# A change to a kernel

A Trainium2 kernel in raw Bass. Each change is traced through the code before it is run; then its result is given, and at the end why.

## The inputs

From the reference program:

~~~python
D_MODEL = 1024
BATCH = 1
SEQ = 1024
DEPTH = 1
CHUNK = 64
NORM_EPS = 1e-6
HG_HEADS = 4
HG_DK = 128
HG_DV = 128
HG_KEY = HG_HEADS * HG_DK
HG_VAL = HG_HEADS * HG_DV
GLA_HEADS = 4
GLA_DK = 64
GLA_DV = 128
GLA_KEY = GLA_HEADS * GLA_DK
GLA_VAL = GLA_HEADS * GLA_DV
GLA_RANK = 16
GLA_TAU = 16.0
ML_HEADS = 4
ML_DK = 64
ML_DV = 128
ML_KEY = ML_HEADS * ML_DK
ML_VAL = ML_HEADS * ML_DV
CONV_K = 4
D_MIX = HG_VAL + GLA_VAL + ML_VAL
SEGMENTS = (
    ("hg_q", HG_KEY), ("hg_f", HG_KEY), ("hg_i", HG_VAL), ("hg_z", HG_VAL),
    ("gla_q", GLA_KEY), ("gla_k", GLA_KEY), ("gla_v", GLA_VAL), ("gla_a", GLA_RANK), ("gla_z", GLA_VAL),
    ("ml_q", ML_KEY), ("ml_k", ML_KEY), ("ml_v", ML_VAL), ("ml_i", ML_HEADS), ("ml_f", ML_HEADS),
    ("ml_o", ML_VAL), ("ml_z", ML_VAL),
)
N_IN = (3 * HG_KEY + HG_VAL) - HG_KEY + HG_VAL + (2 * GLA_KEY + 2 * GLA_VAL + GLA_RANK) + (2 * ML_KEY + 3 * ML_VAL + 2 * ML_HEADS)
_first_inputs = first_inputs
RET_HEADS = 4
def setup_inputs(seed=0):
    out = dict(first_inputs(seed))
    for name, value in second_inputs(seed + 1).items():
        if name != "x":
            out[name + "_2"] = value
    for name, value in third_inputs(seed + 2).items():
        if name != "x":
            out[name + "_3"] = value
    return out
def setup_inputs(seed=0):
    import zlib
    import numpy as np
    out = dict(_drawn_inputs(seed))
    spreads = {}
    factors = {}
    for name, (base, spread) in spreads.items():
        noise = np.random.default_rng([zlib.crc32(name.encode()), seed]).standard_normal(out[name].shape)
        drawn = base * np.exp(spread * noise) if base else spread * noise
        out[name] = jnp.asarray(drawn.astype(out[name].dtype))
    for name, factor in factors.items():
        out[name] = (out[name] * factor).astype(out[name].dtype)
    return out
~~~

## The kernel

This version passes the check below. Parts that the changes do not touch are left out, as marked.

~~~python
from contextlib import ExitStack
import numpy as np
import concourse.bass as bass
from concourse import mybir
from concourse.alu_op_type import AluOpType as ALU
ACT = mybir.ActivationFunctionType
F32 = mybir.dt.float32
F32R = mybir.dt.float32r
U32 = mybir.dt.uint32
P = 128
T = 1024
D = 1024
KD = D // P
C = 128
NCH = T // C
NORM_EPS = 1e-6
# ... lines 17 to 19 left out
    at, out = 0, {}
# ... lines 21 to 25 left out
    def __init__(self, eng, sem, base=0):
        self.eng, self.sem, self.base, self.k = eng, sem, base, 0
# ... lines 28 to 40 left out
def flat(ap):
    return ap.rearrange("p a t -> p (a t)")
def chunks(ap, n=NCH):
    return ap.rearrange("p (c t) -> p c t", c=n)
class Stage:
# ... lines 46 to 55 left out
        Stage.cleared = []
        Stage.ended = Stage.ended + self.sems
    def sb(self, name, shape, dt=F32):
        return self.ctx.enter_context(self.nc.sbuf_tensor(f"{self.name}_{name}", shape, dt, side=self.side))
    def sem(self, name):
        self.sems.append(self.nc.alloc_semaphore(f"{self.name}_{name}"))
        return self.sems[-1]
    def block(self):
        block = self.ctx.enter_context(self.nc.Block())
        @block.gpsimd
        def _(pool):
            for s in Stage.ended:
                pool.sem_clear(s)
            Stage.cleared, Stage.ended = Stage.cleared + Stage.ended, []
        return block
class Core:
    pass
def pair(core, n):
    return core.ps[:, n * T:(n + 1) * T]
class TokenScales:
    def __init__(self, core, st, g1, g2, x, parked, park):
        self.core, self.g1, self.g2, self.x, self.parked, self.park = core, g1, g2, x, parked, park
        self.acc, self.sq = st.sb("acc", [P, 2, T]), st.sb("sq", [P, 2, T])
        self.last, self.var = st.sb("last", [P, 2]), st.sb("var", [P, 2, NCH])
        self.sums = pair(core, 2)[:, 0:2 * NCH].rearrange("p (n c) -> p n c", n=2)
        self.rest = pair(core, 2)[:, 512:512 + 2 * NCH].rearrange("p (c n) -> p c n", n=2)
        self.gains_step, self.squared, self.summed, self.totalled, self.var_step, self.var_ready, self.rooted = (
            st.sem(n) for n in ("gains_step", "squared", "summed", "totalled", "var_step", "var_ready", "rooted"))
# ... lines 84 to 88 left out
    def gains(self, dve):
        core = self.core
# ... lines 91 to 96 left out
    def square(self, act, e, added):
        act.wait_ge(added, e + 1)
        if e >= 3:
            act.wait_ge(self.summed, e - 1)
        dst = self.sq[:, e % 2, :] if e else self.acc[:, 0, :]
        act.activation(dst, self.x[:, e, :], ACT.Square).then_inc(self.squared, 1)
    def sum(self, dve, e):
        g, sq, acc = self.core.gains[:, 0, e:e + 1], self.sq[:, e % 2, :], self.acc
# ... lines 105 to 112 left out
    def add_up(self, pe):
        pe.wait_ge(self.summed, KD - 1)
# ... lines 115 to 118 left out
        ins.then_inc(self.totalled, 1)
        pe.wait_ge(self.squared, KD)
        for c in range(NCH):
            ins = pe.matmul(self.rest[:, c, :], self.sq[:, (KD - 1) % 2, c * C:c * C + C], self.last[:, :],
                            start=True, stop=True)
        ins.then_inc(self.totalled, 1)
    def root(self, act):
        act.wait_ge(self.var_ready, 1)
        act.activation(self.var[:, :, :], self.var[:, :, :], ACT.Sqrt).then_inc(self.rooted, 1)
    def invert(self, dve):
        var, step = self.var, Chain(dve, self.var_step)
        dve.wait_ge(self.totalled, 1)
        step(dve.tensor_copy(var[:, :, :], self.sums))
        dve.wait_ge(self.totalled, 2)
        step(dve.scalar_tensor_tensor(var[:, 0, :], var[:, 0, :], NORM_EPS, self.rest[:, :, 0], ALU.add, ALU.add))
        step(dve.scalar_tensor_tensor(var[:, 1, :], var[:, 0, :], NORM_EPS, var[:, 1, :], ALU.mult, ALU.add))
# ... lines 135 to 141 stand in the diff
        spread_ready, spread_done, normed, rounded, even_cut, odd_cut, side_loaded = (st.sem(n) for n in (
            "spread_ready", "spread_done", "normed", "rounded", "even_cut", "odd_cut", "side_loaded"))
        scale = pair(core, 1)
        cut = (even_cut, odd_cut)
        def cut_h(eng, k):
            eng.wait_ge(rounded, k + 1)
            eng.tensor_tensor(halves[1][:, k, :], h[:, k % ring, :], halves[0][:, k, :], ALU.subtract).then_inc(cut[k % 2], 1)
# ... lines 149 to 155 stand in the diff
            for k in range(KD if park is not None else 0):
# ... lines 157 to 169 stand in the diff
            for half in range(2):
# ... lines 171 to 177 stand in the diff
                act.wait_ge(normed, k + 1)
                act.activation(halves[0][:, k, :], h[:, k % ring, :], ACT.Copy).then_inc(rounded, 1)
        @block.vector
        def _(dve):
            spread_tokens(dve, diag[:, :, :], core.ident[:, :], core.scales[:, 1, :]).then_inc(spread_ready, 1)
            dve.wait_ge(spread_done, 1)
# ... lines 184 to 190 stand in the diff
class Residual:
    def __init__(self, core, st, x, gain):
        self.core, self.x, self.gain, self.diag, self.scale = core, x, gain, st.sb("diag", [P, NCH, C]), pair(core, 2)
        self.spread_ready, self.spread_done = st.sem("spread_ready"), st.sem("spread_done")
    def spread(self, dve):
        spread_tokens(dve, self.diag[:, :, :], self.core.ident[:, :], self.core.scales[:, 0, :]).then_inc(self.spread_ready, 1)
    def multiply(self, pe):
        pe.wait_ge(self.spread_ready, 1)
        for half in range(2):
            ins = pe.matmul(self.scale[:, half * 512:half * 512 + 512], self.core.ones[:, :],
                            flat(self.diag[:, half * NCH // 2:(half + 1) * NCH // 2, :]), start=True, stop=True)
        ins.then_inc(self.spread_done, 1)
    def apply(self, dve, k):
        if k == 0:
            dve.wait_ge(self.spread_done, 1)
        x = self.x[:, k, :]
        dve.scalar_tensor_tensor(x, x, self.core.col(self.gain, k), self.scale, ALU.mult, ALU.mult)
def places(dram, n, first=0):
    return [(dram, first + i, n) for i in range(n)]
def load_input(core, x_dram):
    nc = core.nc
    ring = 4
    with Stage(nc, "ldx") as st:
        xin, squares = st.sb("xin", [P, ring, D]), st.sb("squares", [P, D])
        sums = st.sb("sums", [P, NCH])
        loaded = [st.sem(f"x_loaded{s}") for s in range(ring)]
        turned, kept, cleared, squared, rooted = (st.sem(n) for n in ("turned", "kept", "cleared", "squared", "rooted"))
        block = st.block()
        @block.sync
        def _(sp):
            for c in range(NCH):
                if c >= ring:
                    sp.wait_ge(turned, c + 1 - ring)
                    sp.wait_ge(squared, c + 1 - ring)
                sp.dma_start(xin[:, c % ring, :], x_dram[c * P:(c + 1) * P, :]).then_inc(loaded[c % ring], 16)
        @block.tensor
        def _(pe):
            for c in range(NCH):
                pe.wait_ge(loaded[c % ring], 16 * (c // ring + 1))
                if c >= ring:
                    pe.wait_ge(kept, c + 1 - ring)
                for k in range(KD):
                    ins = pe.transpose(pair(core, c % ring)[:, k * P:(k + 1) * P],
                                       xin[:, c % ring, k * P:(k + 1) * P], core.ident[:, :])
                ins.then_inc(turned, 1)
        @block.scalar
        def _(act):
            act.wait_ge(cleared, 1)
            for c in range(NCH):
                act.wait_ge(loaded[c % ring], 16 * (c // ring + 1))
                if c:
                    act.wait_ge(squared, c)
                act.activation(squares[:, :], xin[:, c % ring, :], ACT.Square, accum_out=sums[:, c:c + 1]).then_inc(squared, 1)
            act.wait_ge(squared, NCH)
            act.activation(sums[:, :], sums[:, :], ACT.Sqrt, scale=1.0 / D, bias=core.const(NORM_EPS)).then_inc(rooted, 1)
        @block.vector
        def _(dve):
            dve.memset(sums[:, :], 0.0).then_inc(cleared, 1)
            dve.tensor_copy(core.gains[:, 1, :], core.cols[:, core.index["norm_w"]:core.index["norm_w"] + KD])
            for c in range(NCH):
                dve.wait_ge(turned, c + 1)
                dve.tensor_copy(core.xT[:, :, c * C:(c + 1) * C], chunks(pair(core, c % ring))).then_inc(kept, 1)
            dve.wait_ge(rooted, 1)
# ... lines 254 to 331 stand in the diff
        self.wt, self.y_hi, self.y_lo = wt, y_hi, y_lo
        self.w = st.sb("w", [P, self.RING, D])
        self.w_hi, self.w_lo = (st.sb(n, [P, self.RING, D], F32R) for n in ("w_hi", "w_lo"))
        self.loaded = [st.sem(f"w_loaded{s}") for s in range(self.RING)]
        self.rounded, self.cut, self.done, self.passed = (st.sem(n) for n in ("w_rounded", "w_cut", "w_done", "w_passed"))
    def load(self, sp, k, u=0, per=0):
        fixed = isinstance(u, int)
        if not fixed or k >= self.RING:
            sp.wait_ge(self.cut, u * per + (k + 1 - self.RING))
        at = (u * per + k) * P if fixed else sp.snap(u * (per * P) + k * P)
        src = self.wt[at:at + P, :] if fixed else self.wt[bass.ds(at, P), :]
        sp.dma_start(self.w[:, k % self.RING, :], src).then_inc(self.loaded[k % self.RING], 16)
    def cut_tile(self, pool, k, u=0, per=0):
        s = k % self.RING
        w, hi, lo = self.w[:, s, :], self.w_hi[:, s, :], self.w_lo[:, s, :]
        if not isinstance(u, int) or k >= self.RING:
            pool.wait_ge(self.done, u * (4 * per) + 4 * (k + 1 - self.RING))
        wait_alone(pool, self.loaded[s], u * (16 * per // self.RING) + 16 * (k // self.RING + 1), self.passed)
        pool.tensor_copy(hi, w).then_inc(self.rounded, 1)
        pool.wait_ge(self.rounded, u * per + (k + 1))
        pool.tensor_tensor(lo, w, hi, ALU.subtract).then_inc(self.cut, 1)
# ... lines 353 to 369 left out
    def passes(self, s, halves, nk=KD, part=0):
        y_hi, y_lo = halves
        for half in range(2):
# ... lines 373 to 379 left out
    def multiply_part(self, pe, out, k, part, halves, y_cut=None):
        nk = KD // 2
        for n, (half, ky, t, w, y, start, stop) in enumerate(self.passes(k % self.RING, halves, nk, part)):
# ... lines 383 to 390 left out
        for n, (part, (half, _, t, w, y, start, stop)) in enumerate(todo):
# ... lines 392 to 400 left out
    def multiply(self, pe, out, k, u=0, per=0, begin=0, end=48, free=None, y_cut=None, halves=None):
        for n, (half, ky, t, w, y, start, stop) in enumerate(self.passes(k % self.RING, halves or (self.y_hi, self.y_lo))):
# ... lines 403 to 417 left out
class Fill:
    def __init__(self, core, st, stream, pair_n, base, before, kinds, places, ring=2):
        self.core, self.stream, self.out, self.slots = core, stream, pair(core, pair_n), 2 * ring
        self.n, self.first, self.per = len(kinds), base + before, before + len(kinds)
        self.kinds, self.places = kinds, places
        self.sb = st.sb("fill_out", [P, 2 * ring, 512])
# ... lines 424 to 434 left out
    def keep(self, act, u, n):
        i, half, s = n // 2, n % 2, n % self.slots
        (func, bias), (park, first, stride) = self.kinds[i], self.places[i]
# ... lines 438 to 442 left out
        at = act.snap(u * (stride * P) + first * P)
        act.wait_ge(self.kept, u * (2 * self.n) + (n + 3))
        act.dma_start(park[bass.ds(at, P), t], self.sb[:, s, :]).then_inc(self.stored[s], 16)
# ... lines 446 to 451 left out
def joined_projection(core, name, stream, base, halves, gates, first, others, dst, back, gain):
    with Stage(core.nc, name) as st:
        sg, first_other, second_other = (st.sb(n, [P, 2, T]) for n in ("sg", "rw", "sb"))
        loaded = [st.sem("loaded0"), st.sem("loaded1")]
        added, gated, g_ready, joined, back_loaded = (st.sem(n) for n in ("added", "gated", "g_ready", "joined", "back_loaded"))
        residual = Residual(core, st, back[0], gain)
        block = st.block()
        @block.sync
        def _(sp):
            for e in range(KD):
                s = e % 2
                if e >= 2:
                    sp.wait_ge(added, e - 1)
# ... lines 465 to 482 stand in the diff
                if e == 1:
                    residual.multiply(pe)
        @block.scalar
        def _(act):
            for e in range(KD):
                act.wait_ge(loaded[e % 2], 48 * (e // 2) + 48)
                act.activation(sg[:, e % 2, :], sg[:, e % 2, :], ACT.Sigmoid).then_inc(g_ready, 1)
# ... lines 490 to 506 left out
def store_output(core, src, out_dram):
    ring = 4
    with Stage(core.nc, "out") as st:
# ... lines 510 to 513 left out
        block = st.block()
        def scale(c):
# ... lines 516 to 521 left out
        def _(pe):
            for c in range(NCH):
                if c >= ring:
                    pe.wait_ge(scaled[c % 2], (c - ring) // 2 + 1)
                for k in range(KD):
                    ins = pe.transpose(pair(core, c % ring)[:, k * P:(k + 1) * P],
                                       src[:, k, c * C:(c + 1) * C], core.ident[:, :])
                ins.then_inc(turned, 1)
        @block.vector
        def _(dve):
            for c in range(0, NCH, 2):
                wait(dve, c)
                dve.tensor_scalar(rows[:, c % ring, :], pair(core, c % ring), scale(c), None, ALU.mult).then_inc(scaled[0], 1)
        @block.scalar
        def _(act):
            for c in range(1, NCH, 2):
                wait(act, c)
                act.activation(rows[:, c % ring, :], pair(core, c % ring), ACT.Copy, scale=scale(c)).then_inc(scaled[1], 1)
        @block.sync
        def _(sp):
            for c in range(NCH):
                sp.wait_ge(scaled[c % 2], c // 2 + 1)
                sp.dma_start(out_dram[c * P:(c + 1) * P, :], rows[:, c % ring, :]).then_inc(stored[c % ring], 16)
            for s in range(ring):
                sp.wait_ge(stored[s], 16 * (NCH // ring))
# ... lines 547 to 568 left out
class Gates:
    H = 4
    def __init__(self, core, st, stream, w_a2, gl, rows_dram, room, scratch):
        self.core, self.stream, self.w_a2, self.gl, self.rows_dram = core, stream, w_a2, gl, rows_dram
        H = self.H
# ... lines 574 to 583 left out
    def load(self, sp):
        sp.dma_start(self.wa2[64:80, :], self.w_a2).then_inc(self.a2_loaded, 16)
    def multiply(self, pe):
        pe.wait_ge(self.a2_loaded, 16)
        pe.wait_ge(self.a_kept, 1)
        pe.wait_ge(self.read, 1)
        for n in range(2):
            for half in range(2):
                t = slice(half * 512, half * 512 + 512)
                ins = pe.matmul(self.out[n][:, t], self.wa2[64:80, n * P:n * P + P], self.aT[:, t], start=True, stop=True)
            ins.then_inc(self.logit_done, 1)
    def activate(self, act):
        core, step = self.core, Chain(act, self.act_step)
# ... lines 597 to 599 left out
        step(act.activation(self.mag, self.mag, ACT.Exp, scale=-1.0))
        act.activation(self.mag, self.mag, ACT.Ln, bias=1.0).then_inc(self.softened, 1)
# ... lines 602 to 609 left out
        act.activation(self.m, self.m, ACT.Exp, scale=-1.0)
# ... lines 611 to 615 left out
    def combine(self, dve, freed):
        core, gl, H = self.core, self.gl, self.H
# ... lines 618 to 625 left out
        for n in range(2):
            dve.wait_ge(self.logit_done, n + 1)
            bias = core.col("gla_b_a2", n)
# ... lines 629 to 650 left out
def hg_branch(core, stream, d, gl, level_mask, fill_kinds, fill_places, parts, y, room):
    units, order = 4, ["f", "q", "v", "z"]
    nt, NE, base = len(order), LEVELS + 1, 1
# ... lines 654 to 657 left out
    with Stage(core.nc, "hg") as st:
# ... lines 659 to 664 left out
        ktok, sq, vT = qs[:, 0, :], qs[:, 1, :], att
# ... lines 666 to 669 left out
        A, B = [pair(core, 0), pair(core, 1)], pair(core, 2)
# ... lines 671 to 673 left out
        block = st.block()
# ... lines 675 to 677 left out
        def _(sp):
            gates.load(sp)
            sp.dma_start(flat(level_mask), d["c_level_mask"]).then_inc(S["mask_loaded"], 16)
            stream.load(sp, 2)
            stream.load_units(sp, base, per, units)
        @block.gpsimd
        def _(pool):
            stream.cut_units(pool, base, per, units)
# ... lines 686 to 747 left out
            act.sem_inc(S["rooted"], 1)
# ... lines 749 to 786 left out
        def _(dve):
# ... lines 788 to 801 left out
            def keep(n, u):
                wait_alone(dve, S["level_done"], u * (LEVELS + 1) + (n + 1), S["passed"])
                src, dst = chunks(A[n % 2]), chunks(att[:, :])
# ... lines 805 to 854 left out
def gla_branch(core, stream, base, source, gl, level_mask, fill_kinds, fill_places, parts, y):
    units, nsub, NE = 2, 2, LEVELS + 1
# ... lines 857 to 859 left out
    with Stage(core.nc, "gla") as st:
# ... lines 861 to 867 left out
        ktok, sq, vT = qs[:, 0, :], qs[:, 1, :], att
# ... lines 869 to 872 left out
        A, B = [pair(core, 0), pair(core, 1)], pair(core, 2)
        def rows(sub):
            return slice(sub * 64, sub * 64 + 64)
        block = st.block()
# ... lines 877 to 894 left out
        def _(pool):
            stream.cut_units(pool, base, fill.n, units)
# ... lines 897 to 1059 left out
def stream_projection(core, name, stream, base, y, back, dst, halves=None, border=None, gained=None):
    with Stage(core.nc, name) as st:
        y_rounded, y_cut, added, back_loaded = (st.sem(n) for n in ("y_rounded", "y_cut", "added", "back_loaded"))
        out = [pair(core, 0), pair(core, 1)]
        halves = halves or (stream.y_hi, stream.y_lo)
        scales = TokenScales(core, st, *border) if border else None
        block = st.block()
        @block.sync
        def _(sp):
            for k in range(KD if back is not None else 0):
                sp.wait_ge(y_cut, k + 1)
                sp.dma_start(dst[:, k, :], back[k * P:(k + 1) * P, :]).then_inc(back_loaded, 16)
            for k in range(2, KD):
                stream.load(sp, base + k)
            for e in range(KD if border else 0):
                scales.store(sp, e, added)
        @block.gpsimd
        def _(pool):
            for k in range(KD - 1):
                stream.cut_tile(pool, base + 1 + k)
        @block.tensor
        def _(pe):
            for e in range(KD):
                if e >= 2:
                    pe.wait_ge(added, e - 1)
                stream.multiply(pe, out[e % 2], base + e, halves=halves, y_cut=y_cut if e == 0 else None)
            if border:
                scales.add_up(pe)
# ... lines 1088 to 1115 left out
def mlstm_branch(core, stream, base, source, rows_dram, x_park, y, x, y_ml):
    units, nsub, H = 2, 2, 4
# ... lines 1118 to 1121 left out
    with Stage(core.nc, "ml") as st:
# ... lines 1123 to 1131 left out
        state, diag = st.sb("state", [P, NCH, P]), st.sb("diag", [P, NCH, C])
        nstate, small = st.sb("nstate", [P, NCH]), st.sb("small", [P, 2, nsub * NCH])
        sq, vT, ktok = brep, att, flat(state[:, :, :])
# ... lines 1135 to 1138 left out
        A, B, F = [pair(core, 0), pair(core, 1)], pair(core, 2), pair(core, 3)
# ... lines 1140 to 1142 left out
        block = st.block()
# ... lines 1144 to 1178 left out
        def _(pool):
            for k in range(KD):
                pool.wait_ge(S["y_rounded"], k + 1)
                pool.tensor_tensor(stream.y_lo[:, k, :], y[:, k, :], stream.y_hi[:, k, :], ALU.subtract).then_inc(S["y_cut"], 1)
            for n in range(KD):
                stream.cut_tile(pool, base + stream.RING - 1 + n)
# ... lines 1185 to 1277 left out
            dve.sem_inc(S["added"], 2)
# ... lines 1279 to 1285 left out
                dve.tensor_tensor(x[:, i, t], F[:, t], x[:, i, t], ALU.add).then_inc(S["added"], 1)
# ... lines 1287 to 1378 left out
        y_rounded, y_cut, added = (st.sem(n) for n in ("y_rounded", "y_cut", "added"))
        out = [pair(core, 0), pair(core, 1)]
        halves = (stream.y_hi, stream.y_lo)
        scales = TokenScales(core, st, *border)
        block = st.block()
        @block.sync
        def _(sp):
            for n in range(2, KD // 2):
                stream.load(sp, base + n)
            for e in range(KD):
                scales.store(sp, e, added)
        @block.gpsimd
        def _(pool):
            for n in range(1, KD // 2):
                stream.cut_tile(pool, base + n)
        @block.tensor
        def _(pe):
            for e in range(KD):
                if e >= 2:
                    pe.wait_ge(added, e - 1)
                stream.multiply_part(pe, out[e % 2], base + e // 2, e % 2, halves, y_cut=y_cut if e == 0 else None)
            scales.add_up(pe)
        @block.scalar
        def _(act):
            for k in range(nk):
                act.activation(halves[0][:, k, :], y[:, k, :], ACT.Copy).then_inc(y_rounded, 1)
            for e in range(KD):
                scales.square(act, e, added)
            scales.root(act)
# ... lines 1408 to 1422 left out
        stream = Stream(st, d["w1"], y_hi, y_lo)
# ... lines 1424 to 1484 left out
def retention_branch(core, stream, d):
    order = ["q0", "q1", "k0", "k1", "v0", "v1", "v2", "v3", "g0", "g1", "g2", "g3"]
    nt, units, NV = len(order), RH, RDV // P
    with Stage(core.nc, "ret") as st:
# ... lines 1489 to 1498 left out
        sq = v[:, :, :, :].rearrange("p c n d -> p (c n d)").rearrange("p (n t) -> p n t", n=NV)
# ... lines 1500 to 1503 left out
        A, B = pair(core, 0), [pair(core, 2), pair(core, 3)]
# ... lines 1505 to 1507 left out
        cut = [8, 24]
        per_chunk_parts = (cut[1] - cut[0]) // NCH
        block = st.block()
        @block.sync
        def _(sp):
            sp.dma_start(rope[:, :, :].rearrange("p a t -> p (a t)"), d["c_rope"]).then_inc(S["tables"], 16)
            sp.dma_start(tab[:, :, :, :].rearrange("p a h t -> p (a h t)"), d["c_ret"]).then_inc(S["tables"], 16)
            stream.load_units(sp, 0, tiles, units)
        @block.gpsimd
        def _(pool):
            stream.cut_units(pool, 1, tiles, units)
# ... lines 1519 to 1675 left out
    ring = len(g_loaded)
    def load(sp, e, added):
        if e >= ring:
            sp.wait_ge(added, e + 1 - ring)
        sp.dma_start(sg[:, e % ring, :], gates[(first + e) * P:(first + e + 1) * P, :]).then_inc(g_loaded[e % ring], 16)
# ... lines 1681 to 1695 left out
        y_rounded, y_cut, gated, added, back_loaded = (st.sem(n) for n in (
            "y_rounded", "y_cut", "gated", "added", "back_loaded"))
        residual = Residual(core, st, back[0], gain)
        load_gate, add = gated_products(core, stream, base, sg, g_loaded, gates, first)
        block = st.block()
# ... lines 1701 to 1714 left out
        def _(pool):
            for e in range(KD):
                stream.cut_tile(pool, base + 1 + e)
        @block.tensor
        def _(pe):
            for e in range(KD):
                if e >= 2:
                    pe.wait_ge(added, e - 1)
                stream.multiply(pe, pair(core, e % 2), base + e, y_cut=y_cut if e == 0 else None)
                if e == 1:
                    residual.multiply(pe)
        @block.scalar
        def _(act):
            for k in range(KD):
                act.activation(stream.y_hi[:, k, :], y[:, k, :], ACT.Copy).then_inc(y_rounded, 1)
# ... lines 1730 to 1741 left out
def convolve(core, dve, pad, acc, u, taken, base, begin=0, end=CW):
# ... lines 1743 to 1757 left out
    nt, ring = 3, 4
# ... lines 1759 to 1764 left out
        (evacuated, gate_stored, padded, multiplied, taken, conv_done, y_rounded, y_cut, gated, added) = (st.sem(n) for n in (
            "evacuated", "gate_stored", "padded", "multiplied", "taken", "conv_done", "y_rounded", "y_cut", "gated", "added"))
        load_gate, add = gated_products(core, stream, base, sg, g_loaded, gates, 0)
# ... lines 1768 to 1770 left out
        block = st.block()
# ... lines 1772 to 1867 left out
        rstd, sq = mean, stage
        load_gate, add = gated_products(core, stream, base, sg, g_loaded, gates, 0)
        block = st.block()
# ... lines 1871 to 1888 left out
        def _(pool):
            for e in range(KD):
                stream.cut_tile(pool, base + 1 + e)
# ... lines 1892 to 1951 left out
        halves = [st.sb(n, [P, KD, T], F32R) for n in ("hi", "lo")]
        stream = Stream(st, d["w2"], *halves)
# ... lines 1954 to 1967 left out
RW_UNIT, SB_UNIT, SSD_TILE, YRS_TILE, YSSD_TILE, O3_TILE = 1, 49, 73, 76, 84, 92
# ... lines 1969 to 1973 left out
    rw, sb = [tile("lo", 0)], []
# ... lines 1975 to 1994 left out
    rw, sb, ssd = (in_tiles(i["w_in_3"][0], t) for t in tile_order_3())
# ... lines 1996 to 2006 left out
def stick_breaking_branch(core, stream, base, y, sb_park, xz_park, gate_park, y_park):
# ... lines 2008 to 2010 left out
    with Stage(core.nc, "sb") as st:
# ... lines 2012 to 2016 left out
        diag = st.sb("diag", [P, 2, C])
# ... lines 2018 to 2030 left out
        def _(sp):
            def load(dst, sem, at):
                src = sb_park[at:at + P, :] if isinstance(at, int) else sb_park[bass.ds(at, P), :]
                sp.dma_start(dst, src).then_inc(sem, 16)
# ... lines 2035 to 2056 left out
        def _(pool):
            stream.cut_units(pool, base, fill.n, units)
# ... lines 2059 to 2169 left out
def ssd_gates(core, stream, base, rows_dram, cols, ct, btok, cb):
    H = SSH
    with Stage(core.nc, "ssdgate") as st:
        pre, bt = st.sb("pre", [P, 2, 3 + T]), st.sb("bt", [P, T])
        raw, mag, dt, cs, ec, de = (st.sb(n, [H, T]) for n in ("raw", "mag", "dt", "cs", "ec", "de"))
# ... lines 2175 to 2181 left out
        def _(sp):
            for n in range(3):
                stream.load(sp, base + stream.RING + n)
            sp.wait_ge(exped, 1)
            sp.dma_start(rows_dram[0:H, :], cs[:, :]).then_inc(stored, 16)
            sp.dma_start(rows_dram[H:2 * H, :], ec[:, :]).then_inc(stored, 16)
            sp.wait_ge(stored, 32)
        @block.gpsimd
        def _(pool):
            for n in range(3):
                stream.cut_tile(pool, base + stream.RING - 1 + n)
# ... lines 2193 to 2265 left out
def ssd_branch(core, stream, base, xz_park, rows_dram, cols, ct, btok, cb, y, y_park, gate_park, out_park):
    units, H = 8, SSH
    colv = cols[:, :].rearrange("p (n c h) -> p n c h", n=3, c=NCH)
    with Stage(core.nc, "ssd") as st:
# ... lines 2270 to 2275 left out
        (pre_set, out_free, conv_done, activated, clamped, expd, att_ready, x_turned, x_ready, update_done, state_ready, out_done,
         z_ready, unit_done, conv_step, dve_step) = (st.sem(n) for n in (
             "pre_set", "out_free", "conv_done", "activated", "clamped", "expd", "att_ready", "x_turned", "x_ready", "update_done",
             "state_ready", "out_done", "z_ready", "unit_done", "conv_step", "dve_step"))
        y_hi, y_lo = (st.sb(n, [P, 4, T], F32R) for n in ("o_hi", "o_lo"))
        raw = (y[:, 4:8, :], st.sb("y_sb", [P, 4, T]))
        sg, ev = st.sb("sg", [P, 2, T]), st.sb("ev", [P, 2, 512])
# ... lines 2283 to 2288 stand in the diff
        heads = [slice(sub * 64, sub * 64 + 64) for sub in range(2)]
# ... lines 2290 to 2295 stand in the diff
            def load_pre(u):
                if u >= 2:
# ... lines 2298 to 2340 left out
            for u in range(units):
# ... lines 2342 to 2349 left out
                if u + 1 < units:
                    stream.load(sp, base + stream.RING + 1 + u)
# ... lines 2352 to 2358 left out
        def _(pool):
            for u in range(units):
                if u % 4 == 0:
                    for k in range(3):
# ... lines 2363 to 2368 stand in the diff
                pe.wait_ge(activated, u + 1)
                for c in range(NCH):
                    s = slice(c * C, c * C + C)
                    ins = pe.transpose(X[:, s], xs[:, u % 2, s], core.ident[:, :])
# ... lines 2373 to 2397 left out
            for u in range(units):
                first = 0 if u == 0 else 16
                fill(u, 0, first)
                update(u)
                fill(u, first, 48)
# ... lines 2403 to 2408 stand in the diff
                act.wait_ge(conv_done, u + 1)
                x = xs[:, u % 2, :]
                act.activation(x, x, ACT.Silu, bias=core.col("ssd_cb", u)).then_inc(activated, 1)
            def clamp(u, sub):
# ... lines 2413 to 2415 left out
                for c in range(NCH):
                    s = slice(c * C, c * C + C)
                    ins = act.activation(att[:, u % 2, sub, s], crep[:, sub, s], ACT.Relu, scale=-1.0,
                                         bias=colv[:, 0, c, u * 2 + sub:u * 2 + sub + 1])
                ins.then_inc(clamped, 1)
            def decays(u):
                act.wait_ge(clamped, 2 * u + 2)
                for sub in range(2):
                    a = att[:, u % 2, sub, :]
                    act.activation(a, a, ACT.Exp, scale=-1.0).then_inc(expd, 1)
            def round_y(b):
                act.wait_ge(y_loaded[b], 64)
                for k in range(4):
                    act.activation(y_hi[:, k, :], raw[b][:, k, :], ACT.Copy).then_inc(y_rounded, 1)
            def keep(u, n):
                half = n % 2
# ... lines 2432 to 2437 stand in the diff
                clamp(0, sub)
            decays(0)
            silu(0)
            round_y(0)
            for u in range(units):
# ... lines 2443 to 2452 left out
                keep(u, 3)
                if u == 3:
# ... lines 2455 to 2460 stand in the diff
            def convolve(u):
                x, taps = xs[:, u % 2, :], Chain(dve, conv_step, 3 * u)
                dve.wait_ge(loaded[u % 2], 16 * (u // 2) + 16)
                if u >= 2:
                    dve.wait_ge(unit_done, u - 1)
                taps(dve.tensor_scalar(x, pre[:, u % 2, 0:T], core.col("ssd_cw0", u), None, ALU.mult))
                for j in range(1, 4):
                    ins = dve.scalar_tensor_tensor(x, pre[:, u % 2, j:j + T], core.col(f"ssd_cw{j}", u), x, ALU.mult, ALU.add)
# ... lines 2469 to 2541 left out
                if u == 3:
                    cut_last(1)
# ... lines 2544 to 2549 stand in the diff
    r, k, v, kk, b, lw, cum, bonus = (F[:, n, :] for n in range(8))
    NL = LEVELS - 1
    with Stage(core.nc, "rw") as st:
        up, yo = st.sb("up", [P, P]), st.sb("yo", [P, T])[:, :]
        raw = st.sb("raw", [P, 1 + T])
# ... lines 2555 to 2557 left out
        X, (XT, al1) = raw[:, 1:], (st.sb(n, [P, T]) for n in ("XT", "al1"))
# ... lines 2559 to 2917 left out
def block_3(core, d):
    nc = core.nc
    with Stage(nc, "b3") as st:
        with Stage(nc, "h3", side="right") as st_h:
            h_hi, h_lo = (st_h.sb(n, [P, KD, T], F32R) for n in ("hT_hi", "hT_lo"))
            stream = Stream(st, d["w3"], h_hi, h_lo)
            with Stage(nc, "consts3") as s1:
# ... lines 2925 to 2927 left out
                with Stage(nc, "rws") as s2:
                    core.level_mask = s2.sb("level_mask", [P, LEVELS, P])
                    norm_and_first_tile(core, "rms3", core.xT, (h_hi, h_lo), stream, pair(core, 2), core.x_parked[1],
                             loads=((mats[:, :, :].rearrange("p a b -> p (a b)"), d["c_mat3"]),
                                    (masks[:, :, :].rearrange("p a b -> p (a b)"), d["c_mask3"]),
                                    (flat(core.level_mask), d["c_level_mask"])))
                    lo = s2.sb("lo", [P, T])
                    rwkv_branch(core, stream, d["w_up"], lo, core.xT, d["y_park"], d["gate_park"], d["sb_park"])
                with Stage(nc, "sbs") as s2:
# ... lines 2937 to 2939 left out
            s2 = st.ctx.enter_context(Stage(nc, "ssds"))
# ... lines 2941 to 2944 left out
        ssd_branch(core, stream, YRS_TILE, d["xz_park"], d["ssd_rows"], cols, ct, btok, cb, y, d["y_park"], d["gate_park"],
                   d["out_park"])
# ... lines 2947 to 2953 stand in the diff
                              border=("final_g_3", "final_g_3", x, None, None), gained=core.xT)
SEG1 = segments([("hg_q", 512), ("hg_f", 512), ("hg_i", 512), ("hg_z", 512), ("gla_q", 256), ("gla_k", 256),
# ... lines 2956 to 2996 left out
def pack_columns(i):
    index, parts, at = {}, [], 0
    for name, vec in columns(i):
        n = -(-vec.size // P)
        col = np.zeros(n * P, np.float32)
# ... lines 3002 to 3034 left out
def build(nc, d, out, index, blocks=(1, 2, 3)):
# ... lines 3036 to 3038 left out
    with ExitStack() as ctx:
# ... lines 3040 to 3045 left out
        core.scales = ctx.enter_context(nc.sbuf_tensor("token_scales", [P, 2, NCH], F32))
        core.gains = ctx.enter_context(nc.sbuf_tensor("border_gains", [P, 2, KD], F32))
# ... lines 3048 to 3056 left out
            def _(sp):
                for n in names:
                    sp.dma_start(tiles[n][:, :], d["c_" + n]).then_inc(got, 16)
                sp.dma_start(core.cols[:, :], d["cols"]).then_inc(got, 16)
                sp.wait_ge(got, 16 * (len(names) + 1))
# ... lines 3062 to 3083 left out
~~~

## The check

Each version is built for the chip and then run in the instruction-level simulator with its race detector on. The run must end, and the outputs must be finite and agree with the reference within bounds. A version can fail by a data race, a semaphore race, a deadlock, NaN or inf, wrong values, a read of memory that it has not written, or a refusal by the build. The simulator fills memory that was never written with NaN and refuses most reads of bytes that still belong to an earlier tile.

## Change 1, to the kernel above

~~~diff
--- before.py
+++ after.py
@@ -135,7 +135,7 @@
         dve.tensor_tensor(var[:, 1, :], var[:, 1, :], self.rest[:, :, 1], ALU.add).then_inc(self.var_ready, 1)
         dve.wait_ge(self.rooted, 1)
         dve.reciprocal(self.core.scales[:, :, :], self.var[:, :, :])
-def norm_and_first_tile(core, name, x, halves, stream, out, parked, loads=(), park=None):
+def norm_and_first_tile(core, name, x, halves, stream, out, parked=None, loads=(), park=None, first=0, gain=None):
     ring = 4
     with Stage(core.nc, name) as st:
         h, diag = st.sb("h", [P, ring, T]), st.sb("diag", [P, NCH, C])
@@ -149,7 +149,7 @@
         block = st.block()
         @block.sync
         def _(sp):
-            for n in range(stream.RING):
+            for n in ((first + stream.RING,) if first else range(stream.RING)):
                 stream.load(sp, n)
             for to, at in loads:
                 sp.dma_start(to, at).then_inc(side_loaded, 16)
@@ -157,13 +157,15 @@
                 sp.dma_start(park[k * P:(k + 1) * P, :], x[:, k, :]).then_inc(parked, 16)
             if loads:
                 sp.wait_ge(side_loaded, 16 * len(loads))
-            sp.wait_ge(parked, 16 * KD)
+            if parked is not None:
+                sp.wait_ge(parked, 16 * KD)
         @block.gpsimd
         def _(pool):
-            stream.cut_tile(pool, 0)
+            if first == 0:
+                stream.cut_tile(pool, 0)
             for k in range(1, KD, 2):
                 cut_h(pool, k)
-            stream.cut_tile(pool, 1)
+            stream.cut_tile(pool, first + 1)
         @block.tensor
         def _(pe):
             pe.wait_ge(spread_ready, 1)
@@ -171,7 +173,7 @@
                 ins = pe.matmul(scale[:, half * 512:half * 512 + 512], core.ones[:, :],
                                 flat(diag[:, half * NCH // 2:(half + 1) * NCH // 2, :]), start=True, stop=True)
             ins.then_inc(spread_done, 1)
-            stream.multiply(pe, out, 0, y_cut=cut)
+            stream.multiply(pe, out, first, y_cut=cut)
         @block.scalar
         def _(act):
             for k in range(KD):
@@ -184,7 +186,7 @@
             for k in range(KD):
                 if k >= ring:
                     dve.wait_ge(cut[k % 2], (k - ring) // 2 + 1)
-                dve.scalar_tensor_tensor(h[:, k % ring, :], x[:, k, :], core.gains[:, 1, k:k + 1], scale, ALU.mult, ALU.mult) \
+                dve.scalar_tensor_tensor(h[:, k % ring, :], x[:, k, :], core.col(gain, k) if gain else core.gains[:, 1, k:k + 1], scale, ALU.mult, ALU.mult) \
                     .then_inc(normed, 1)
                 if k % 2:
                     cut_h(dve, k - 1)
@@ -254,78 +256,6 @@
             dve.reciprocal(core.scales[:, 1, :], sums[:, :])
 def spread_tokens(dve, diag, ident, values):
     return dve.tensor_tensor(diag, per_chunk(ident), values.unsqueeze(2).to_broadcast([P, NCH, C]), ALU.mult)
-def rms_norm(core, name, src, gain, dst, eps=NORM_EPS, park=None, halves=None, stream=None, loads=()):
-    with Stage(core.nc, name) as st:
-        sq, acc = st.sb("sq", [P, 2, T]), st.sb("acc", [P, T])
-        std, diag = st.sb("std", [P, NCH]), st.sb("diag", [P, NCH, C])
-        (squared, added, summed, rooted, inverted, spread_ready, spread_done, normed, parked, rounded, cut, side_loaded) = (
-            st.sem(n) for n in ("squared", "added", "summed", "rooted", "inverted", "spread_ready",
-                                "spread_done", "normed", "parked", "rounded", "cut", "side_loaded"))
-        total, rstd = pair(core, 0)[:, 0:NCH], pair(core, 1)
-        block = st.block()
-        @block.sync
-        def _(sp):
-            if stream is not None:
-                for n in range(stream.RING):
-                    stream.load(sp, n)
-            for to, at in loads:
-                sp.dma_start(to, at).then_inc(side_loaded, 16)
-            if park is not None:
-                for k in range(KD):
-                    sp.dma_start(park[k * P:(k + 1) * P, :], src[:, k, :]).then_inc(parked, 16)
-                sp.wait_ge(parked, 16 * KD)
-            if loads:
-                sp.wait_ge(side_loaded, 16 * len(loads))
-        if stream is not None:
-            @block.gpsimd
-            def _(pool):
-                stream.cut_tile(pool, 0)
-        @block.scalar
-        def _(act):
-            act.activation(acc[:, :], src[:, 0, :], ACT.Square).then_inc(squared, 1)
-            for k in range(1, KD):
-                if k >= 3:
-                    act.wait_ge(added, k - 2)
-                act.activation(sq[:, k % 2, :], src[:, k, :], ACT.Square).then_inc(squared, 1)
-            act.wait_ge(summed, 1)
-            act.activation(std[:, :], total, ACT.Sqrt, bias=core.const(eps)).then_inc(rooted, 1)
-            if halves:
-                for k in range(KD):
-                    act.wait_ge(normed, k + 1)
-                    act.activation(halves[0][:, k, :], sq[:, k % 2, :], ACT.Copy).then_inc(rounded, 1)
-        @block.tensor
-        def _(pe):
-            pe.wait_ge(added, KD - 1)
-            for c in range(NCH):
-                ins = pe.matmul(total[:, c:c + 1], acc[:, c * C:c * C + C], core.mean_d[:, 0:1], start=True, stop=True)
-            ins.then_inc(summed, 1)
-            pe.wait_ge(spread_ready, 1)
-            for half in range(2):
-                ins = pe.matmul(rstd[:, half * 512:half * 512 + 512], core.ones[:, :],
-                                flat(diag[:, half * NCH // 2:(half + 1) * NCH // 2, :]), start=True, stop=True)
-            ins.then_inc(spread_done, 1)
-        @block.vector
-        def _(dve):
-            for k in range(1, KD):
-                dve.wait_ge(squared, k + 1)
-                if k >= 2:
-                    dve.wait_ge(added, k - 1)
-                dve.tensor_tensor(acc[:, :], acc[:, :], sq[:, k % 2, :], ALU.add).then_inc(added, 1)
-            dve.wait_ge(rooted, 1)
-            dve.reciprocal(std[:, :], std[:, :]).then_inc(inverted, 1)
-            dve.wait_ge(inverted, 1)
-            spread_tokens(dve, diag[:, :, :], core.ident[:, :], std[:, :]).then_inc(spread_ready, 1)
-            dve.wait_ge(spread_done, 1)
-            for k in range(KD + 1):
-                if k < KD:
-                    if halves and k >= 2:
-                        dve.wait_ge(cut, k - 1)
-                    dve.scalar_tensor_tensor(sq[:, k % 2, :] if halves else dst[:, k, :], src[:, k, :], core.col(gain, k),
-                                             rstd, ALU.mult, ALU.mult).then_inc(normed, 1)
-                if halves and k:
-                    dve.wait_ge(rounded, k)
-                    dve.tensor_tensor(halves[1][:, k - 1, :], sq[:, (k - 1) % 2, :], halves[0][:, k - 1, :],
-                                      ALU.subtract).then_inc(cut, 1)
 class Stream:
     RING = 2
     def __init__(self, st, wt, y_hi, y_lo):
@@ -465,18 +395,19 @@
                 for to, at in ((sg, gates[(first + e) * P:(first + e + 1) * P, :]), (first_other, others[e * P:(e + 1) * P, :]),
                                (second_other, others[(KD + e) * P:(KD + e + 1) * P, :])):
                     sp.dma_start(to[:, s, :], at).then_inc(loaded[s], 16)
-                stream.load(sp, base + stream.RING + e)
+                if e:
+                    stream.load(sp, base + stream.RING + e)
                 if e < KD // 2:
                     for k in range(2 * e, 2 * e + 2):
                         sp.dma_start(back[0][:, k, :], back[1][k * P:(k + 1) * P, :]).then_inc(back_loaded, 16)
             sp.wait_ge(back_loaded, 16 * KD)
         @block.gpsimd
         def _(pool):
-            for n in range(KD):
+            for n in range(1, KD):
                 stream.cut_tile(pool, base + stream.RING - 1 + n)
         @block.tensor
         def _(pe):
-            for e in range(KD):
+            for e in range(1, KD):
                 if e >= 2:
                     pe.wait_ge(added, e - 1)
                 stream.multiply(pe, pair(core, e % 2), base + e, halves=halves)
@@ -2283,6 +2214,10 @@
         y_loaded = [st.sem("rw_loaded"), st.sem("sb_loaded")]
         y_rounded, y_cut, kept, gated = (st.sem(n) for n in ("y_rounded", "y_cut", "kept", "gated"))
         g_loaded, stored = ([st.sem(f"{n}{e}") for e in range(2)] for n in ("g_loaded", "stored"))
+        acc, sq = raw[1][:, 0, :], raw[1][:, 1:3, :]
+        var = st.sb("var", [P, NCH])
+        squared, summed, totalled, var_step, var_ready, rooted = (
+            st.sem(n) for n in ("squared", "summed", "totalled", "var_step", "var_ready", "rooted"))
         c_loaded, e_loaded = st.sem("c_loaded"), st.sem("e_loaded")
         loaded, z_loaded = ([st.sem(f"{n}{par}") for par in range(2)] for n in ("loaded", "z_loaded"))
         A, F, X, U = (pair(core, n) for n in range(4))
@@ -2290,6 +2225,9 @@
         def g_rows(u):
             g = u // 4
             return slice(g * 64, g * 64 + 64)
+        def squares(u):
+            return {5: (0, 1, 2), 6: (3, 4), 7: (5, 6)}.get(u, ())
+        total, rest = X[:, 0:NCH], X[:, 512:512 + NCH]
         block = st.block()
         @block.sync
         def _(sp):
@@ -2363,6 +2301,12 @@
                         pool.wait_ge(y_rounded, u + k + 1)
                         pool.tensor_tensor(y_lo[:, k, :], raw[u // 4][:, k, :], y_hi[:, k, :], ALU.subtract).then_inc(y_cut, 1)
                 stream.cut_tile(pool, base + stream.RING - 1 + u)
+                for e in squares(u):
+                    if e:
+                        pool.wait_ge(squared, e + 1)
+                        if e >= 2:
+                            pool.wait_ge(summed, e - 1)
+                        pool.tensor_tensor(acc, acc, sq[:, e % 2, :], ALU.add).then_inc(summed, 1)
         @block.tensor
         def _(pe):
             def turn(u):
@@ -2403,6 +2347,15 @@
                 products(u)
                 if u + 1 < units:
                     turn(u + 1)
+            pe.wait_ge(summed, units - 2)
+            for c in range(NCH):
+                ins = pe.matmul(total[:, c:c + 1], acc[:, c * C:c * C + C], core.mean_d[:, 0:1], start=True, stop=True)
+            ins.then_inc(totalled, 1)
+            pe.wait_ge(squared, units)
+            for c in range(NCH):
+                ins = pe.matmul(rest[:, c:c + 1], sq[:, (units - 1) % 2, c * C:c * C + C], core.mean_d[:, 0:1],
+                                start=True, stop=True)
+            ins.then_inc(totalled, 1)
         @block.scalar
         def _(act):
             def silu(u):
@@ -2432,6 +2385,12 @@
                 act.wait_ge(gated, 4 * u + n + 1)
                 act.wait_ge(stream.done, 4 * (base + u) + n + 1)
                 act.activation(ev[:, half, :], F[:, half * 512:half * 512 + 512], ACT.Copy).then_inc(kept, 1)
+            def square(e):
+                act.wait_ge(y_cut, 8)
+                act.wait_ge(unit_done, e + 1)
+                if e >= 3:
+                    act.wait_ge(summed, e - 2)
+                act.activation(sq[:, e % 2, :] if e else acc, y[:, e, :], ACT.Square).then_inc(squared, 1)
             act.sem_inc(kept, 2)
             act.sem_inc(gated, 2)
             for sub in range(2):
@@ -2455,6 +2414,11 @@
                     round_y(1)
                 if u + 1 < units:
                     silu(u + 1)
+                for e in squares(u):
+                    square(e)
+            square(units - 1)
+            act.wait_ge(var_ready, 1)
+            act.activation(var[:, :], var[:, :], ACT.Sqrt).then_inc(rooted, 1)
         @block.vector
         def _(dve):
             step = Chain(dve, dve_step)
@@ -2544,6 +2508,13 @@
             dve.wait_ge(out_done, units)
             take_out(units - 1)
             finish(units - 1)
+            dve.wait_ge(totalled, 1)
+            dve.tensor_copy(var[:, :], total).then_inc(var_step, 1)
+            dve.wait_ge(totalled, 2)
+            dve.wait_ge(var_step, 1)
+            dve.scalar_tensor_tensor(var[:, :], var[:, :], NORM_EPS, rest, ALU.add, ALU.add).then_inc(var_ready, 1)
+            dve.wait_ge(rooted, 1)
+            dve.reciprocal(core.scales[:, 1, :], var[:, :])
 def rwkv_branch(core, stream, w_up, lo, F, y_park, gate_park, sb_park):
     order = ["r", "k", "v", "g"]
     nt, units = 4, 4
@@ -2947,7 +2918,7 @@
         with Stage(nc, "y3", side="right") as st_y:
             halves = [st_y.sb(n, [P, KD, T], F32R) for n in ("y_hi", "y_lo")]
             x = st_y.sb("x", [P, KD, T])
-            rms_norm(core, "rms_ssd", y, "ssd_ng", None, halves=halves)
+            norm_and_first_tile(core, "rms_ssd", y, halves, stream, pair(core, 0), first=YSSD_TILE, gain="ssd_ng")
             joined_projection(core, "yssd", stream, YSSD_TILE, halves, d["gate_park"], 2 * KD, d["out_park"], core.xT,
                               (x, d["x_park"]), "final_gain_2")
             stream_projection(core, "o3", stream, O3_TILE, core.xT, None, x, halves,
~~~

### Trace

1. The diff in order.
 - `norm_and_first_tile`: `parked=None`, `first`, `gain` added. With `first` set, sync loads only tile `first + RING`, pool cuts only `first + 1`, PE multiplies tile `first`.
 - `rms_norm` deleted.
 - `joined_projection`: load skipped at e=0, cuts from n=1, PE loop from e=1.
 - `ssd_branch`: `acc`, `sq` alias `raw[1]`; new `var`; six semaphores; `squares(u)`; `total`, `rest` in `X` (pair 2).
 - `ssd_branch` pool adds squares, PE sums them after the loop, ACT squares and takes the root, DVE writes `core.scales[:, 1, :]`.
 - `block_3`: `rms_norm` call replaced by `norm_and_first_tile(..., pair(core, 0), first=YSSD_TILE, gain="ssd_ng")`.

2. Tile accounting. YSSD_TILE = 84, RING = 2. Before: `joined_projection` loaded 86..93, cut 85..92, multiplied 84..91. After: the norm stage loads `first + stream.RING` = 86, cuts 85, multiplies 84; the joined stage loads 87..93, cuts 86..92, multiplies 85..91. The union is unchanged. `load(sp, 86)` with u=0 waits `cut >= 86 + 1 - 2 = 85`, so tiles 0..84 are cut. `ssd_branch` pool cuts `base + RING - 1 + u` with base YRS_TILE = 76: 77..84. Tile 84 is therefore cut before this stage, and tile 85 is loaded by `base + RING + 1 + u`, at u=6: 76+2+1+6 = 85. `cut_tile(pool, 85)` waits `done >= 4*(85+1-2) = 336`, that is 84 tiles done, 0..83, which ends with ssd's last multiply, tile 83. Consistent.

3. Does pool cutting 85 after `cut_h` deadlock? `cut_h(pool, k)` for k = 1, 3, 5, 7 waits `rounded`, from ACT, which waits `normed`, from DVE, which waits `cut[k % 2]` at (k-4)//2+1. For k=4: cut[0] >= 1, issued by DVE itself at k=1 via `cut_h(dve, 0)`. For k=5: cut[1] >= 1, pool's k=1. No wait leads back to tile 85. SP loads 86 only needs cut 85 and that is already counted: `cut >= 85` means 85 tiles cut, 0..84. It closes.

4. `spread_tokens` in the norm reads `core.scales[:, 1, :]`. Its writer is now ssd's final `dve.reciprocal(core.scales[:, 1, :], var)`, followed by the end of that block. The old path wrote `std` itself. Is anything else holding row 1? Residual reads row 0; the joined stage's gain "final_gain_2" uses row 0, `core.scales[:, 0, :]`, written by an earlier border. Row 1 is rewritten by the later border. Fine. Different semaphores guard this pair only by the block's end, as in `load_input`.

5. PSUM of the norm stage. `scale = pair(core, 1)`, out = pair(core, 0). The old stage used pair 0 for totals and pair 1 for rstd. `joined_projection` then uses `pair(core, e % 2)`: e=0 in pair 0 is the pre-computed product, e=1 goes into pair 1, which was `scale`; the stage boundary orders it. Residual's scale is pair 2. The DVE in the joined stage must wait for `stream.done` of tile 84, which is an absolute count, so it is met already. The PE at e=2 waits `added >= 1`. Unchanged.

6. `residual.multiply(pe)` runs at `if e == 1`, still reached in `range(1, KD)`. The rings `loaded[s]` of the joined stage are unaffected. In sync at e=0 the stream load is dropped only.

7. `halves` in the norm: `halves[0]`, `halves[1]` are y_hi, y_lo of "y3". `stream.multiply(pe, out, first, y_cut=cut)`: the `multiply` body is left out, and `halves=None` gives `halves or (self.y_hi, self.y_lo)`. The stream of `block_3` was made as `Stream(st, d["w3"], h_hi, h_lo)`, where `h_hi, h_lo` are tensors of `Stage(nc, "h3", side="right")`. The joined stage passes `halves=halves` explicitly, and so does "o3". The new call at tile 84 does not pass halves, so the weights of tile 84 meet the operands `h_hi, h_lo`, not the new `y_hi, y_lo`.

8. Question: are `h_hi` and `y_hi` the same bytes? "h3" is entered with `with Stage(nc, "h3", side="right") as st_h:` and its indented body ends before `ssd_branch`, whose call is dedented to the level of "b3"; "y3" is then opened on `side="right"` too. Between them, `ssd_branch` runs in its own Stage, whose side is its default and which is closed by then. "y3" allocates first `y_hi` then `y_lo`, each [P, KD, T] F32R, and "h3" allocated first `hT_hi` then `hT_lo`, the same shapes, dtype and side. If the right-hand stack starts at the same position, the two pairs get the same addresses. Lines 2941 and 2942, which create `cols`, `ct` and others, sit in "ssds", a Stage on the default side. So addresses coincide if nothing else lives on the right between.

9. That coincidence gives the right bytes only if a stale handle is acceptable. The matmul names the tensor `hT_hi`, which was freed when "h3" exited; the bytes now belong to `y_hi`. The check refuses most reads of bytes that still belong to an earlier tile, and the question is whether the reference is judged by address or by handle. In raw code the operand is an address with a dtype and shape. If by address, the `y_hi` bytes were written by ACT and the `y_lo` bytes by DVE and pool in this stage, and the `y_cut` waits inside `multiply` order them. Does passing code use this already? `ssd_branch` and `stream_projection` print `halves` arguments where the operand is not the stream's own: the o3 call passes `halves`, the joined call passes `halves`. Every user after "h3" closes names its operands explicitly.

10. The address argument can be examined further. Memory is a per-side stack of context managers, so after "h3" exits, the right side returns to its earlier position. "y3" then puts `y_hi` at the position of `hT_hi`, 8*1024*4 = 32 KiB, and `y_lo` at `hT_lo`, the next 32 KiB. `x` follows. The stages in "h3" with default side do not matter. Layout is equal, so the data the matmul would read is that of the new halves. Whether the hunk's builder lets a released tensor be an operand is not settled by a printed line.

11. The ssd squares. `acc = raw[1][:, 0, :]`, `sq = raw[1][:, 1:3, :]`, in `y_sb`, read by `round_y(1)` and by pool's subtract at u=4 (k from 0 to 2). `square` waits `y_cut >= 8`, so both readers are finished. Squares of u=5: e=0,1,2, after `keep(5, 3)`; `unit_done >= 3`. Pool e=1: `squared >= 2`; e=2: `squared >= 3` and `summed >= 1`. ACT e=3 at u=6: `summed >= 1`, frees sq[1]. e=4: `summed >= 2`. e=5 and 6 at u=7; e=7 last: `unit_done >= 8`, `summed >= 5`, frees sq[1] after e=5. Pool performs e=1..6, so summed ends at 6 = units - 2, PE's wait. Pool's e=0 is skipped and squared orders it: `squared >= 2` covers e=0.

12. Deadlock: pool at u=5 waits ACT's squares after ACT's own unit 5; pool has tile 82 already cut by then. ACT at unit 6 needs tile 82 products, and tile 83 is cut at u=6 after `squares(5)`. `unit_done >= 3` is long past. `square(4)` at u=6 needs `summed >= 2`, pool's e=2 at u=5. `square(6)` needs `summed >= 4`, pool's e=4 at u=6, after cutting tile 83, `done >= 4*82`, tile 81. No cycle appears.

13. PSUM: `total` in X's first bank, `rest` in its second. PE writes both after `turn(7)`'s use of X; the last DVE reader of X must precede. PE's `products(7)` depends on that turned x. DVE copies `total` after `totalled >= 1` while PE writes `rest` in another bank. `squared >= 8` implies `unit_done >= 8`. DVE's `var` chain waits `var_step` between steps. mean_d carries 1/D, and NORM_EPS is added once: right arithmetic. The final `var` is [P, NCH], 32 bytes.

14. Weighing: the ssd sums, tile counts and waits close. The one odd access is the PE reading `stream.y_hi, stream.y_lo` in the "rms_ssd" stage under names whose stage is closed. The stack layout puts the new halves at those very bytes, written and ordered by `rounded` and `cut`, so by address the values are right. The forecast leans to a pass, with a refused read of a released tensor as the chief alternative.

Verdict before the run: it passes the check (chance of passing: 60 in 100).

### Result

The version read memory that it had not written, or went out of bounds.

~~~text
RuntimeError: Attempt to read data for sbuf tensor h3_hT_hi (id: 101) accessed memory that's potentially conflicting with
  - y3_y_hi (line 59, 
~~~

## Why change 1 failed

Another version passed the same check. Against the failing version:

~~~diff
--- before.py
+++ after.py
@@ -173,7 +173,7 @@
                 ins = pe.matmul(scale[:, half * 512:half * 512 + 512], core.ones[:, :],
                                 flat(diag[:, half * NCH // 2:(half + 1) * NCH // 2, :]), start=True, stop=True)
             ins.then_inc(spread_done, 1)
-            stream.multiply(pe, out, first, y_cut=cut)
+            stream.multiply(pe, out, first, y_cut=cut, halves=halves)
         @block.scalar
         def _(act):
             for k in range(KD):
~~~

The message names a read through `h3_hT_hi` that is "potentially conflicting with" `y3_y_hi`. `hT_hi` and `hT_lo` are created in `Stage(nc, "h3", side="right")`, and `stream = Stream(st, d["w3"], h_hi, h_lo)` keeps them as `y_hi`, `y_lo`. That stage ends before `ssd_branch`; `Stage(nc, "y3", side="right")` then allocates `y_hi`, `y_lo` of the same shape and dtype.

The changed norm stage ends its PE work with `stream.multiply(pe, out, first, y_cut=cut)`. Inside, `self.passes(k % self.RING, halves or (self.y_hi, self.y_lo))` falls back to the released pair, so the first product of tile 84 reads `hT_hi` while `y_hi` is live there.

The deciding rule comes from the check's description and the message: most reads of bytes that belong to another tile are refused, judged by the tensor named and not by the address alone.

The repair passes `halves=halves`, so the matmul names the live tensors: a cure of the wrong name. On a chip the operand is an address. The Trainium skill's SBUF page describes an operand as one start address with steps and counts. If both pairs start at the same place, which is likely but has no printed address, the chip would have read the right data, already ordered by `cut`; only the checker would object. Not run.

The trace in hindsight. Steps 7 to 10 reached the exact place: step 7 states that tile 84 would meet `h_hi, h_lo`. Step 9 then quoted the rule and left open whether it goes by address or by handle; step 14 chose address. The check's sentence, that the simulator "refuses most reads of bytes that still belong to an earlier tile", already shows that bytes have an owner, so a matching address does not excuse a stale name. Step 9's own finding, that the joined and "o3" calls both pass `halves`, pointed the same way. Its mention of a `halves` argument in `ssd_branch` has no printed support: that call shows none, and the stage makes its own `y_hi, y_lo`.

Step 10's equal layout is plausible, but no printed address proves it.

Step 2 treats `cut >= 85` as a wait already satisfied by 0..84, which is consistent with the load of tile 86. Step 13's claim that the last reader of `X` precedes `total` rests on a dependency whose lines it does not quote.

No second fault was named.

To carry over. When a call is moved to a place where a stage has closed, check every default operand that an object such as `stream` stored at construction: the tensor named must still own its bytes, which a released one does not once a new one has written them, even at the same address.
